# A change to a kernel

A Trainium2 kernel in raw Bass. Each change is traced through the code before it is run; then its result is given, and at the end why.

## The inputs

From the reference program:

~~~python
D_MODEL = 1024
BATCH = 1
SEQ = 512
DEPTH = 1
CONV_DIM = D_MODEL
CONV_KERNEL = 31
SSM_EXPAND = 2
SSM_DIM = SSM_EXPAND * D_MODEL
SSM_HEAD_DIM = 64
SSM_HEADS = SSM_DIM // SSM_HEAD_DIM
SSM_GROUPS = 4
SSM_STATE = 128
SSM_CONV = 4
SSM_CHUNK = 128
SSM_BC = 2 * SSM_GROUPS * SSM_STATE
FFN_DIM = 2816
FFN_CONV = 3
DN_ALPHA = (2 * DEPTH) ** 0.25
DN_BETA = (8 * DEPTH) ** -0.25
LN_EPS = 1e-5
RMS_EPS = 1e-5
IN_SIZES = (2 * CONV_DIM, SSM_DIM, SSM_DIM + SSM_BC, SSM_HEADS, D_MODEL, D_MODEL)
IN_DIM = sum(IN_SIZES)
DEPTH_2 = 2
N_META = 16
MIX_WIDTH = D_MODEL
ATTN_WIDTH = MIX_WIDTH // 2
CONV_WIDTH = MIX_WIDTH - ATTN_WIDTH
HEAD_DIM = 64
N_Q_HEADS = ATTN_WIDTH // HEAD_DIM
N_KV_HEADS = 2
GROUP = N_Q_HEADS // N_KV_HEADS
KV_WIDTH = N_KV_HEADS * HEAD_DIM
CONV_GROUPS = 8
CONV_K = 3
WINDOW = 128
BLOCK = 128
LEAD_PAD = BLOCK - N_META
ROPE_THETA = 500000.0
ROT_DIM = HEAD_DIM // 4
D_FF = 4 * D_MODEL
IN_WIDTH = ATTN_WIDTH + 2 * KV_WIDTH + 3 * CONV_WIDTH
def setup_inputs(seed=0):
    out = dict(first_inputs(seed))
    for name, value in second_inputs(seed + 1).items():
        if name != "x":
            out[name + "_2"] = value
    return out
def setup_inputs(seed=0):
    import zlib
    import numpy as np
    out = dict(_drawn_inputs(seed))
    spreads = {}
    factors = {'conv_dw_b': 4.177,
     'conv_ln_g': 3.74,
     'conv_ln_b': 7.72,
     'ssm_conv_b': 6.191,
     'ssm_d': 6.994,
     'ssm_norm_w': 3.715,
     'ffn_dw_b': 6.411,
     'sinks_2': 8.0}
    for name, (base, spread) in spreads.items():
        noise = np.random.default_rng([zlib.crc32(name.encode()), seed]).standard_normal(out[name].shape)
        drawn = base * np.exp(spread * noise) if base else spread * noise
        out[name] = __import__('jax').numpy.asarray(drawn.astype(out[name].dtype))
    for name, factor in factors.items():
        out[name] = (out[name] * factor).astype(out[name].dtype)
    return out
~~~

## The kernel

This version passes the check below. Parts that the changes do not touch are left out, as marked.

~~~python
import math
from contextlib import ExitStack
import numpy as np
import concourse.bass as bass
from concourse import mybir
F32 = mybir.dt.float32
F32R = mybir.dt.float32r
ALU = mybir.AluOpType
ACT = mybir.ActivationFunctionType
AX_X = mybir.AxisListType.X
P = 128
D = 1024
KD = D // P
T = 512
SSM = 2 * D
HEADS, HEAD_P = SSM // 64, 64
GROUPS, STATE, CHUNK = 4, 128, 128
CHUNKS = T // CHUNK
GH = HEADS // GROUPS
GP = GH // 2
# ... lines 21 to 26 stand in the diff
LAYERS = 2
META = 16
L = T + META
HALF = L // 2
WIN = 128
# ... lines 32 to 39 left out
NEG = -1.0e30
# ... lines 41 to 48 left out
def make_plan():
    plan, u, z = {}, 0, 0
    first = [("dt", 1, 1, KD), ("xbc", XBCT // 2, 2, KD), ("z_glu", 4 * GROUPS, 2, KD),
# ... lines 52 to 56 left out
    for name, n, nm, nk in first + [(f"{a}_{l}", n, nm, nk) for l in range(LAYERS) for a, n, nm, nk in layer]:
# ... lines 58 to 61 left out
PLAN, UNITS = make_plan()
COLS = {}
def _place_cols():
    at = 0
    for name, n in [("ln_in_g", KD), ("ln_in_b", KD), ("conv_w", KD * TAPS), ("conv_b", KD), ("conv_ln_g", KD),
# ... lines 67 to 76 left out
CONST1 = {"ident": 0, "ones": 128, "causal": 256, "last": 384}
# ... lines 78 to 80 left out
def build(nc, xT, metaT, wstream, cols_d, heads_d, const1_d, const2_d, acs_d, outT):
    ctx = ExitStack()
    with ctx:
        sems = {}
        def sem(name):
            sems[name] = ctx.enter_context(nc.semaphore(name))
            return sems[name]
# ... lines 88 to 102 left out
        def at(name, off, n, dt=F32, parts=P):
            assert R + off + 4 * n <= R_END, (name, R + off + 4 * n - R_END)
            return nc.alloc_sbuf_tensor_at(name, [parts, n], dt, offset=R + off)
        TB = 4 * T
        H0 = (R_END - R - 4 * KD * L) // 32 * 32
        x_in = at("x_in", 32 * TB, KD * T)
        xbc = at("xbc", 0, XBCT * T)
        ssd0 = 24 * TB
        xdt = at("xdt", ssd0, 4 * T)
        xds = at("xds", ssd0 + 4 * TB, 3 * T)
        st = at("st", ssd0 + 7 * TB, 3 * T)
        b_slot = at("b_slot", ssd0 + 10 * TB, T)
        bt_sb = at("bt_sb", ssd0 + 11 * TB, T)
        acs_b = [at(f"acs_b{s}", ssd0 + (12 + s) * TB, T) for s in range(2)]
        m_slot = [at(f"m_slot{s}", ssd0 + (14 + s) * TB, T) for s in range(2)]
        c_slot = [at(f"c_slot{s}", ssd0 + (16 + s) * TB, T) for s in range(2)]
        x_slot = c_slot
        tok = at("tok", ssd0 + 18 * TB, 256)
        ends = at("ends", ssd0 + 18 * TB + 1024, 256)
        zs = [at(f"zs{j}", ssd0 + (19 + j) * TB, T) for j in range(GP)]
        dtt = [at(f"dtt{s}", ssd0 + (23 + s) * TB, T, parts=32) for s in range(8)]
        heads = at("heads", ssd0 + 31 * TB, 8, parts=32)
        yn_lo = at("yn_lo", 0, XT * T, F32R)
        yn_hi = at("yn_hi", 16 * TB, XT * T, F32R)
        VW = T + TAPS - 1
        v0 = ssd0 + 23 * TB
        vpad = at("vpad", v0, KD * VW)
        vo0 = v0 + 4 * KD * VW + (-4 * KD * VW) % 64
        vout = at("vout", vo0, KD * T)
        t0 = ssd0 + 16 * TB
        rst4 = sumsq = at("sumsq", t0, 4 * T)
        ysq = [at(f"ysq{s}", t0 + (4 + s) * TB, T) for s in range(2)]
# ... lines 135 to 140 stand in the diff
        clo = at("clo", 0, KD * T, F32R)
        mixhi = at("mixhi", 24 * TB, KD * T, F32R)
        mixlo = at("mixlo", v0, KD * T, F32R)
        res1 = at("res1", vo0, KD * T)
        fhi = at("fhi", 0, FT * T, F32R)
        flo = at("flo", FT * TB, FT * T, F32R)
        fg = [[at(f"fg{s}{m}", (2 * FT + 2 * s + m) * TB, T) for m in range(2)] for s in range(2)]
        res2 = at("res2", (2 * FT + 4) * TB, KD * T)
        assert (2 * FT + 4 + KD) * TB <= H0
# ... lines 150 to 183 left out
        def bank(b, n=512, off=0, parts=P):
            return PS[0:parts, b * 512 + off:b * 512 + off + n]
# ... lines 186 to 189 left out
        def col(name, k):
            a = COLS[name][0]
            if isinstance(k, int):
                return cols[:, a + k:a + k + 1]
            return cols[:, bass.ds(k + a, 1)]
        def cut(t, start, n):
            return t[:, start:start + n] if isinstance(start, int) else t[:, bass.ds(start, n)]
        ident, ones = const1[:, 0:128], const1[:, 128:256]
        causal, last_row = const1[:, 256:384], const1[:, 384:512]
# ... lines 199 to 208 left out
        def norm_sems(name, what="pe act dve hi lo"):
            return {a: sem(f"{name}_{a}") for a in what.split()}
        def after(eng, counter, value):
            eng.wait_ge(counter.sem, value + counter.base)
        n_in, n_conv, n_1, n_2 = ({a: Counter(s) for a, s in norm_sems(name).items()}
# ... lines 214 to 225 stand in the diff
        y_normed, yhi_ok, ylo_ok = sem("y_normed"), sem("yhi_ok"), sem("ylo_ok")
        xin_ok, vout_ok = sem("xin_ok"), sem("vout_ok")
        mix_ok, mixhi_ok, mixlo_ok = sem("mix_ok"), sem("mixhi_ok"), sem("mixlo_ok")
        r1_ok, r2_ok = sem("r1_ok"), sem("r2_ok")
        fa_ok, ft_ok, fs_ok, ff_ok, fhi_ok, flo_ok = (sem(a) for a in ("ffn_acc", "ffn_tap0", "ffn_silu", "ffn_prod",
# ... lines 231 to 248 left out
        def hold(eng, s, value, who):
            if isinstance(s, Counter):
                s, value = s.sem, value + s.base
            if isinstance(value, int):
                assert value >= 0
                if value > 0:
                    eng.wait_ge(s, value)
            else:
                eng.wait_ge(s, value)
                eng.sem_inc(turn[who])
        def unit_loop(eng, stage, body, tail=0):
            pairs = (stage.n - tail) // 2
            if pairs > 0:
                with eng.Fori(0, pairs) as i:
# ... lines 263 to 267 left out
        def _(sp):
# ... lines 269 to 274 left out
            with sp.Fori(1, UNITS // 2) as i:
                for s in range(2):
                    sp.wait_ge(lo_ready, 2 * i + s - 1)
                    sp.dma_start(raw[s][:, :], wstream[bass.ds(2 * i + s, 1)].rearrange("a p n -> (a p) n")
                                 ).then_inc(raw_in[s], 16)
            for u in range(UNITS // 2 * 2, UNITS):
# ... lines 281 to 283 left out
            sp.dma_start(outT, hres[:, :].rearrange("p (k t) -> p k t", k=KD)[:, :, META:L]).then_inc(out_done, 16)
            sp.wait_ge(out_done, 16)
        @block.gpsimd
        def _(pool):
            def low(s, value):
# ... lines 289 to 299 stand in the diff
                wh, wl = whi[wslot][:, blk * P:(blk + 1) * P], wlo[wslot][:, blk * P:(blk + 1) * P]
                n = len(out)
                for o, h in zip(out, hi):
                    nc.tensor.matmul(o, wh, h, start=first, stop=False)
                for o, h in zip(out, lo):
# ... lines 305 to 311 left out
            def tile(stage, hi, lo, width, parts, s, m, ks, bank0=0):
                slot = stage.slot(s)
                out = [bank(bank0 + slot * 2 * parts + m * parts + h, width) for h in range(parts)]
                for k in ks:
                    cs = [k * width * parts + h * width for h in range(parts)]
                    mm = passes(out, slot, m * stage.nk + k, [hi[:, c:c + width] for c in cs],
                                [lo[:, c:c + width] for c in cs], k == 0, k == stage.nk - 1)
                if ks[-1] == stage.nk - 1:
                    mm.then_inc(tile0_done if m < stage.nm - 1 else unit_done, 1)
            def linear(stage, hi, lo, width, parts=1, ready=None, together=0, hooks=None):
# ... lines 322 to 350 left out
                if straight // 2 < stage.n // 2:
                    with pe.Fori(straight // 2, stage.n // 2) as i:
# ... lines 353 to 379 left out
            for j, t in enumerate((dtt[6], dtt[5])):
                for c in range(CHUNKS):
# ... lines 382 to 385 left out
            nc.tensor.matmul(bank(5, 128), last_row, tok[:, 0:128], start=True, stop=True).then_inc(end_ps, 1)
            pe.wait_ge(ends_ok, 1)
            stage = PLAN["z_glu"]
            with pe.Fori(0, GROUPS) as g:
# ... lines 390 to 393 left out
                def x_transposes(j):
                    hold(pe, x_ok, g * GP + (j + 1), "pe")
                    hold(pe, xdt_ok, g * GP + max(j - 1, 0), "pe")
                    for c in range(CHUNKS):
                        mm = nc.tensor.transpose(bank(j % 2, P, c * P), x_slot[j % 2][:, c * P:(c + 1) * P], ident)
                    mm.then_inc(xt_ps, 1)
                def head(q):
                    j, hh = q // 2, q % 2
                    if hh == 0:
                        hold(pe, y_ok, g * GP + max(j - 1, 0), "pe")
                    hold(pe, mc_ok, g * GH + (q + 1), "pe")
                    for c in range(CHUNKS):
                        o = PS[64 * hh:64 * hh + 64, (j % 2) * 512 + c * P:(j % 2) * 512 + (c + 1) * P]
                        mm = nc.tensor.matmul(o, xdt[:, c * T + q * 64:c * T + q * 64 + 64],
                                              m_slot[hh][:, c * P:(c + 1) * P], start=True, stop=(c == 0))
                        if c:
                            mm = nc.tensor.matmul(o, st[:, (c - 1) * T + q * 64:(c - 1) * T + q * 64 + 64],
                                                  c_slot[hh][:, c * P:(c + 1) * P], start=False, stop=True)
                    mm.then_inc(y_mm, 1)
                hold(pe, b_ok, g + 1, "pe")
                hold(pe, st_ok, g, "pe")
# ... lines 415 to 421 stand in the diff
                mm.then_inc(cb_ps, 1)
                z_glu(0, 0)
                hold(pe, y_ok, g * GP, "pe")
                x_transposes(0)
# ... lines 426 to 430 left out
                hold(pe, xds_ok, g + 1, "pe")
                hold(pe, bt_ok, g + 1, "pe")
                for c in range(CHUNKS - 1):
                    mm = nc.tensor.matmul(bank(c), bt_sb[:, c * P:(c + 1) * P], xds[:, c * T:(c + 1) * T],
                                          start=True, stop=True)
                mm.then_inc(st_ps, 1)
                z_glu(1, 1)
                hold(pe, st_ok, g + 1, "pe")
                head(0)
                head(1)
                z_glu(2, 0)
                head(2)
                head(3)
                z_glu(2, 1)
                head(4)
# ... lines 446 to 453 stand in the diff
                pe.wait_ge(v_ok, KD)
                for g in range(GROUPS):
                    mm = nc.tensor.matmul(bank(4 + g), ones, sumsq[:, g * T:(g + 1) * T], start=True, stop=True)
                mm.then_inc(ss_ps, 1)
            def conv_variance():
                variance(n_conv)
            def conv_mean():
                pe.wait_ge(ss_std, GROUPS)
                mean(n_conv, vout_ok)
# ... lines 463 to 473 left out
            with pe.Fori(0, KD // 2) as i:
# ... lines 475 to 489 left out
            for l, y in enumerate(layers):
# ... lines 491 to 509 left out
                with pe.Fori(0, NB) as b:
# ... lines 511 to 535 left out
                with pe.Fori(0, NB) as b:
# ... lines 537 to 554 left out
        def _(act):
# ... lines 556 to 559 left out
            def split_next(stage, i, s):
                if isinstance(i, int) and stage.u0 + 2 * i + s + 2 >= UNITS:
# ... lines 562 to 572 left out
            def ln_squares(n, src):
                for k in range(KD):
# ... lines 575 to 577 left out
                    nc.scalar.activation(sq1[k % 2][:, :], src[:, k * T:(k + 1) * T], ACT.Square).then_inc(n["act"].sem, 1)
            def ln_std(n):
                after(act, n["pe"], KD + 1)
                nc.scalar.activation(std[:, 0:T], bank(6), ACT.Sqrt, bias=col("eps5", 0), scale=1.0 / D
                                     ).then_inc(n["act"].sem, 1)
            def ln_out(n, src, g, b, func, dst, hi, tiles=range(KD)):
                for k in tiles:
                    after(act, n["dve"], KD + k + 1)
                    nc.scalar.activation(dst(k), src[:, k * T:(k + 1) * T], func, bias=col(b, k), scale=col(g, k))
# ... lines 587 to 591 left out
            def squares(n, tile, nk, ready=None, value=None):
# ... lines 593 to 599 left out
                nc.scalar.activation(split2(std[:, :]), wide(6), ACT.Sqrt, bias=col("eps6", 0),
                                     scale=1.0 / (nk * P)).then_inc(n["act"].sem, 1)
            def highs(n, nk, first):
                for k in range(nk):
                    after(act, n["dve"], k + 1)
                    nc.scalar.activation(ahi[:, (first + k) * L:(first + k + 1) * L], nv[k % 2][:, :], ACT.Copy
# ... lines 606 to 614 left out
            nc.scalar.activation(dtt[0][:, :], bank(0, parts=32), ACT.Identity, bias=heads[:, 0:1]
# ... lines 616 to 618 left out
            nc.scalar.activation(heads[:, 2:3], heads[:, 1:2], ACT.Exp)
            drain()
            nc.scalar.activation(dtt[2][:, :], dtt[1][:, :], ACT.Exp, scale=-1.0).then_inc(dt_exp, 1)
            stage = PLAN["xbc"]
            def xbc_unit(i, s, slot):
                for m in range(2):
                    k = 4 * i + (2 * s + m)
                    nc.scalar.activation(cut(xbc, 2048 * i + (2 * s + m) * T, T), bank(2 * slot + m), ACT.Identity,
                                         bias=col("ssm_b", k), scale=col("ssm_w", 4 * k + 3)).then_inc(conv4_acc, 1)
                for m in range(2):
# ... lines 629 to 632 left out
                    tile = cut(xbc, 2048 * i + (2 * s + m) * T, T)
# ... lines 634 to 639 left out
            nc.scalar.activation(tok[:, :], bank(4, 256), ACT.Copy).then_inc(dt_tok, 1)
            act.wait_ge(end_in, 1)
            nc.scalar.activation(ends[:, 0:128], ends[:, 0:128], ACT.Exp)
            nc.scalar.activation(ends[:, 128:256], bank(5, 128), ACT.Exp)
            drain().then_inc(ends_ok, 1)
            act.wait_ge(scratch_in, 32)
# ... lines 646 to 651 stand in the diff
                def x_copy(j):
                    if j < 2:
                        hold(act, y_mm, g * GH, "act")
                    else:
                        hold(act, xt_ps, g * GP + (j - 1), "act")
                    nc.scalar.activation(x_slot[j % 2][:, :], cut(xbc, g * (GP * T) + j * T, T), ACT.Copy
                                         ).then_inc(x_ok, 1)
                def z_unit(u):
                    slot = stage.slot(0)
                    split_next(stage, 2 * g + u // 2, 0)
                    hold(act, yg_ok, g * GP, "act")
# ... lines 663 to 665 left out
                    drain().then_inc(zs_ok, 1)
                def glu_unit(u):
                    slot = stage.slot(1)
                    split_next(stage, 2 * g + u // 2, 1)
                    hold(act, v_ok, 2 * g, "act")
# ... lines 671 to 678 stand in the diff
                                  .partition_broadcast(P)).then_inc(acs_in[s], 16)
                x_copy(0)
                x_copy(1)
                hold(act, bt_ps, g + 1, "act")
                hold(act, st_ps, g, "act")
                nc.scalar.activation(bt_sb[:, 0:384], bank(2, 384), ACT.Copy).then_inc(bt_ok, 1)
# ... lines 685 to 698 stand in the diff
            with act.Fori(0, XT // 2) as i:
                for m in range(2):
                    hold(act, ysq_sum, 2 * i, "act")
                    nc.scalar.activation(ysq[m][:, :], cut(xbc, 2 * T * i + m * T, T), ACT.Square).then_inc(ysq_ok, 1)
            def gate(stage, u, dst):
# ... lines 704 to 708 left out
            def y_high(tiles):
                for k in tiles:
# ... lines 711 to 717 left out
            for g in range(GROUPS):
                nc.scalar.activation(rst4[:, g * T:(g + 1) * T], bank(4 + g), ACT.Sqrt, bias=col("eps5", 0),
                                     scale=1.0 / (GP * P)).then_inc(ss_std, 1)
# ... lines 721 to 727 left out
            conv_out = (vout, "conv_ln_g", "conv_ln_b", ACT.Silu, lambda k: vout[:, k * T:(k + 1) * T], chi)
            gate(stage, 0, ga)
            gate(stage, 1, ga)
            ln_squares(n_conv, vout)
# ... lines 732 to 736 left out
            def mix_unit(i, s, slot):
                for m in range(2):
                    hold(act, mix_ok, 4 * i + (2 * s + m + 1), "act")
                    c = 2048 * i + (2 * s + m) * T
                    nc.scalar.activation(cut(mixhi, c, T), cut(gb, c, T), ACT.Copy).then_inc(mixhi_ok, 1)
# ... lines 742 to 747 left out
            def up_unit(i, s, slot):
                for m in range(2):
                    k = 2 * i + (s + m * FT)
                    hold(act, flo_ok, 2 * i, "act")
                    nc.scalar.activation(fg[s][m][:, :], bank(2 * slot + m), ACT.Identity, bias=col("ffn_b", k),
                                         scale=col("ffn_w", 3 * k + 2)).then_inc(fa_ok, 1)
# ... lines 754 to 756 left out
                nc.scalar.activation(cut(fhi, 2 * T * i + s * T, T), fg[s][1][:, :], ACT.Copy).then_inc(fhi_ok, 1)
# ... lines 758 to 767 left out
            for l, y in enumerate(layers):
# ... lines 769 to 803 left out
                with act.Fori(0, NB) as b:
                    hold(act, y["o_ps"], 2 * b, "act")
                    nc.scalar.activation(q_slot[:, :].rearrange("p (j t) -> p j t", j=4),
                                         qpad[:, :].rearrange("p (j t) -> p j t", j=4)[:, :, bass.ds(b * WIN, WIN)],
                                         ACT.Copy)
                    nc.scalar.activation(k_slot[:, :], cut(kpad, b * WIN, 2 * WIN), ACT.Copy)
                    nc.scalar.activation(v_slot[:, :], cut(vtok, b * WIN, 2 * WIN), ACT.Copy)
                    drain().then_inc(y["slot_ok"].sem, 1)
                    for z in range(2):
                        hold(act, y["neg_ok"], 2 * b + (z + 1), "act")
                        for j in range(4):
                            p = sc[z][:, j * 256:(j + 1) * 256]
                            nc.scalar.activation(p, p, ACT.Exp, bias=small[:, 8 * z + j:8 * z + j + 1],
                                                 accum_out=small[:, 16 + 8 * z + j:17 + 8 * z + j])
                        nc.scalar.activation(small[:, 32 + 8 * z:36 + 8 * z], small[:, 32 + 8 * z:36 + 8 * z], ACT.Exp)
# ... lines 819 to 829 left out
                nc.scalar.activation(small[:, 48:48 + NB], small[:, 48:48 + NB], ACT.Sqrt, bias=col("eps6", 0),
                                     scale=1.0 / 512).then_inc(y["astd_ok"].sem, 1)
                with act.Fori(0, NB) as b:
                    hold(act, y["yt_ps"], b + 1, "act")
                    nc.scalar.activation(ya[:, :].rearrange("p (j t) -> p j t", j=4)[:, :, bass.ds(b * WIN, WIN)],
# ... lines 835 to 853 left out
                for h in range(2):
                    stage = PLAN[f"up{h}_{l}"]
                    rl_ok, f_ok, f2hi_ok, f2lo_ok = (y[f"{a}{h}"] for a in ("rl_ok", "f_ok", "f2hi_ok", "f2lo_ok"))
                    def up_body(i, s, slot):
                        for m in range(2):
                            hold(act, f2lo_ok, 4 * i, "act")
                            o = nc.scalar.activation(split2(rl[2 * s + m][:, :]), wide(slot * 4 + 2 * m), ACT.Relu)
                            o.then_inc(rl_ok.sem if m == 0 else psum_free[slot], 1)
                        for m in range(2):
                            hold(act, f_ok, 4 * i + (2 * s + m + 1), "act")
                            nc.scalar.activation(cut(f2hi, 4 * L * i + (2 * s + m) * L, L), rl[2 * s + m][:, :], ACT.Copy
# ... lines 865 to 869 left out
                    tail = 2 if stage.u0 + stage.n == UNITS else 0
# ... lines 871 to 877 left out
        def _(dve):
            drain = nc.vector.drain
            v = nc.vector
            def tap(acc, ps, w, sh, n=T):
                return v.scalar_tensor_tensor(acc[:, sh:n], ps[:, 0:n - sh], w, acc[:, sh:n], ALU.mult, ALU.add)
            def layer_norm(n, src, hi, lo):
                after(dve, n["pe"], 1)
                for k in range(KD):
                    t = src[:, k * T:(k + 1) * T]
                    v.scalar_tensor_tensor(t, bank(4), -1.0 / D, t, ALU.mult, ALU.add).then_inc(n["dve"].sem, 1)
# ... lines 888 to 890 left out
                def low(k):
                    after(dve, n["hi"], k + 1)
                    c = slice(k * T, (k + 1) * T)
                    v.tensor_tensor(lo[:, c], src[:, c], hi[:, c].bitcast(F32), ALU.subtract).then_inc(n["lo"].sem, 1)
                for k in range(KD):
                    t = src[:, k * T:(k + 1) * T]
                    v.tensor_tensor(t, t, rstd[:, 0:T], ALU.mult).then_inc(n["dve"].sem, 1)
                    if hi is not None and k >= 2:
                        low(k - 2)
                if hi is not None:
                    low(KD - 2)
                    low(KD - 1)
            def add_up(tile, done):
                drain()
                v.tensor_tensor(acc1[:, :], acc1[:, :], tile, ALU.add).then_inc(done, 1)
            def lows(n, k, first):
                after(dve, n["hi"], k + 1)
                c = slice((first + k) * L, (first + k + 1) * L)
                v.tensor_tensor(alo[:, c], nv[k % 2][:, :], ahi[:, c].bitcast(F32), ALU.subtract).then_inc(n["lo"].sem, 1)
            def scaled(n, tile, nk, g, first, by_row=True):
# ... lines 911 to 914 left out
                for k in range(nk):
                    if k >= 2:
                        drain()
                    if by_row:
                        v.scalar_tensor_tensor(nv[k % 2][:, :], tile(k), col(g, k), rstd[:, :], ALU.mult, ALU.mult
                                               ).then_inc(n["dve"].sem, 1)
                    else:
                        v.tensor_scalar(nv[k % 2][:, :], tile(k), col(g, k), None, ALU.mult).then_inc(n["dve"].sem, 1)
                    if k >= 1:
                        lows(n, k - 1, first)
                lows(n, nk - 1, first)
            def residual(n, g):
# ... lines 927 to 929 left out
                for k in range(KD):
                    t = zres[:, k * L:(k + 1) * L]
                    v.scalar_tensor_tensor(t, t, col(g, k), rstd[:, :], ALU.mult, ALU.mult)
                drain()
                for k in range(KD):
                    t, h = zres[:, k * L:(k + 1) * L], hres[:, k * L:(k + 1) * L]
                    v.tensor_tensor(h, h, t, ALU.add).then_inc(n["dve"].sem, 1)
# ... lines 937 to 939 left out
            for k in range(KD):
                add_up(x_in[:, k * T:(k + 1) * T], xin_ok)
# ... lines 942 to 944 left out
            v.tensor_scalar(r_[:, :], e_[:, :], 2.0, None, ALU.add)
# ... lines 946 to 953 left out
            for d in (13, 11, 9, 7, 5, 3):
                drain()
                v.scalar_tensor_tensor(q_[:, :], q_[:, :], 1.0 / d, s2[:, :], ALU.add, ALU.mult)
            drain()
            v.scalar_tensor_tensor(q_[:, :], q_[:, :], 1.0, s_[:, :], ALU.add, ALU.mult)
            v.tensor_scalar(x_[:, :], x_[:, :], 0.0, None, ALU.max)
            drain()
            v.scalar_tensor_tensor(dt_[:, :], q_[:, :], 2.0, x_[:, :], ALU.mult, ALU.add).then_inc(dt_ready, 1)
# ... lines 962 to 964 left out
            for c in range(CHUNKS):
                cs = slice(c * CHUNK, (c + 1) * CHUNK)
                o = v.tensor_tensor_scan(acs[:, cs], const1[0:32, 128:256], r_[:, cs], 0.0, ALU.mult, ALU.add)
            o.then_inc(dt_ready, 1)
            stage = PLAN["xbc"]
            def xbc_unit(i, s):
                slot = stage.slot(s)
                for m in range(2):
# ... lines 973 to 975 left out
                    for w in (2, 1, 0):
                        sh = 3 - w
                        o = v.scalar_tensor_tensor(cut(xbc, c + sh, T - sh), bank(2 * slot + m, T - sh),
                                                   col("ssm_w", 4 * k + w), cut(xbc, c + sh, T - sh),
                                                   ALU.mult, ALU.add)
                        if w:
                            drain()
                    o.then_inc(conv4_tap if m == 0 else psum_free[slot], 1)
            unit_loop(dve, stage, xbc_unit)
            dve.wait_ge(end_ps, 1)
# ... lines 986 to 1006 stand in the diff
                    hold(dve, xt_ps, g * GP + (j + 1), "dve")
                    for hh in range(2):
                        o = v.tensor_tensor(
                            xdt3[:, :, j * P + hh * 64:j * P + (hh + 1) * 64],
                            bank(j % 2).rearrange("p (c n) -> p c n", c=CHUNKS)[:, :, hh * 64:(hh + 1) * 64],
                            tok[:, 128:256].rearrange("p (c h) -> p c h", c=CHUNKS)[:, :, bass.ds(g * GH + (2 * j + hh), 1)]
                            .to_broadcast([P, CHUNKS, HEAD_P]), ALU.mult)
                    o.then_inc(xdt_ok, 1)
                drain()
                for c in range(CHUNKS - 1):
                    o = v.tensor_tensor(xds[:, c * T:(c + 1) * T].rearrange("p (h n) -> p h n", h=GH),
                                        xdt[:, c * T:(c + 1) * T].rearrange("p (h n) -> p h n", h=GH),
# ... lines 1019 to 1024 stand in the diff
                    drain()
                    v.tensor_tensor(st[:, c * T:(c + 1) * T].rearrange("p (h n) -> p h n", h=GH),
                                    st[:, (c - 1) * T:c * T].rearrange("p (h n) -> p h n", h=GH),
                                    ends[:, bass.ds(g * GH + (128 + c * 32), GH)].unsqueeze(2)
                                    .to_broadcast([P, GH, HEAD_P]), ALU.mult)
# ... lines 1030 to 1045 stand in the diff
                    v.scalar_tensor_tensor(t, t, col("ssm_d", g * GP + j), bank(j % 2), ALU.mult, ALU.add
                                           ).then_inc(y_ok, 1)
                    hold(dve, zs_ok, 2 * g + (j // 2 + 1), "dve")
                    drain()
                    v.tensor_tensor(t, t, zs[j][:, :], ALU.mult).then_inc(yg_ok, 1)
                def glu(h):
                    slot = stage.slot(1)
                    hold(dve, sig_ok, 2 * g + (h + 1), "dve")
# ... lines 1054 to 1074 stand in the diff
                dve.wait_ge(acs_in[s], 16 * (HEADS // 2 + 1))
            with dve.Fori(0, GROUPS) as g:
                acc = cut(sumsq, T * g, T)
                for j in range(GP):
                    hold(dve, ysq_ok, GP * g + (j + 1), "dve")
                    if j == 0:
                        v.tensor_copy(acc, ysq[0][:, :]).then_inc(ysq_sum, 1)
# ... lines 1082 to 1089 stand in the diff
            drain()
            def y_low(k):
                dve.wait_ge(yhi_ok, k + 1)
                c = slice(k * T, (k + 1) * T)
                v.tensor_tensor(yn_lo[:, c], xbc[:, c], yn_hi[:, c].bitcast(F32), ALU.subtract).then_inc(ylo_ok, 1)
            for k in range(XT):
                c = slice(k * T, (k + 1) * T)
                v.scalar_tensor_tensor(xbc[:, c], xbc[:, c], col("ssm_norm", k), rst4[:, k // GP * T:(k // GP + 1) * T],
# ... lines 1098 to 1101 left out
            y_low(XT - 1)
            stage_s = PLAN["ssm_out"]
            def ssm_out_unit(i, s):
                slot = stage_s.slot(s)
                u = 2 * i + s
# ... lines 1107 to 1114 stand in the diff
            stage_c = PLAN["conv_out"]
            def mix_unit(i, s):
                slot = stage_c.slot(s)
                g = stage_c.u0 + s + 1
                for m in range(2):
# ... lines 1120 to 1124 left out
                    o = v.tensor_tensor(cut(ga, c, T), cut(ga, c, T), bank(2 * slot + m), ALU.mult)
# ... lines 1126 to 1128 left out
                    v.tensor_tensor(cut(gb, c, T), cut(gb, c, T), cut(ga, c, T), ALU.add).then_inc(mix_ok, 1)
                for m in range(2):
                    c = 2048 * i + (2 * s + m) * T
                    hold(dve, mixhi_ok, 4 * i + (2 * s + m + 1), "dve")
                    v.tensor_tensor(cut(mixlo, c, T), cut(gb, c, T), cut(mixhi, c, T).bitcast(F32), ALU.subtract
# ... lines 1134 to 1136 left out
            def w_o_unit(i, s):
                slot = stage_w.slot(s)
                for m in range(2):
# ... lines 1140 to 1144 left out
                    o = v.scalar_tensor_tensor(cut(res1, c, T), cut(ahi, c, T).bitcast(F32), ALPHA,
                                               bank(2 * slot + m), ALU.mult, ALU.add)
# ... lines 1147 to 1149 left out
                    v.scalar_tensor_tensor(cut(res1, c, T), cut(alo, c, T).bitcast(F32), ALPHA, cut(res1, c, T),
                                           ALU.mult, ALU.add)
                    add_up(cut(res1, c, T), r1_ok)
# ... lines 1153 to 1156 left out
            def up_unit(i, s):
                slot = stage_u.slot(s)
                for m in range(2):
                    k = 2 * i + (s + m * FT)
                    hold(dve, fa_ok, 4 * i + (2 * s + m + 1), "dve")
                    tap(fg[s][m], bank(2 * slot + m), col("ffn_w", 3 * k + 1), 1)
                    drain()
                    tap(fg[s][m], bank(2 * slot + m), col("ffn_w", 3 * k), 2).then_inc(
# ... lines 1165 to 1170 left out
                v.tensor_tensor(cut(flo, c, T), fg[s][1][:, :], cut(fhi, c, T).bitcast(F32), ALU.subtract
# ... lines 1172 to 1175 left out
            with dve.Fori(0, KD // 2) as i:
                for t in range(2):
                    c = 2 * T * i + t * T
                    hold(dve, unit_done, 4 * i + (stage_d.u0 + 2 * t + 2), "dve")
                    v.scalar_tensor_tensor(cut(res2, c, T), cut(ahi, c, T).bitcast(F32), ALPHA, bank(2 * t),
                                           ALU.mult, ALU.add).then_inc(psum_free[0], 1)
                    drain().then_inc(psum_free[1], 1)
                    v.scalar_tensor_tensor(cut(res2, c, T), cut(alo, c, T).bitcast(F32), ALPHA, cut(res2, c, T),
                                           ALU.mult, ALU.add)
                    add_up(cut(res2, c, T), r2_ok)
            layer_norm(n_2, res2, None, None)
            for l, y in enumerate(layers):
# ... lines 1188 to 1201 left out
                for u in range(3, 9):
# ... lines 1203 to 1205 left out
                    if u < 7:
# ... lines 1207 to 1212 left out
                        acc = yconv[:, j * L:(j + 1) * L]
                        v.tensor_scalar(acc, up_[:, 0:L], col(w2, 3 * j), None, ALU.mult)
                        for w in (1, 2):
                            drain()
                            v.scalar_tensor_tensor(acc, up_[:, w:w + L], col(w2, 3 * j + w), acc, ALU.mult, ALU.add)
                    else:
                        drain()
                        for m in range(2):
# ... lines 1221 to 1225 left out
                            acc = split2(yconv[:, j * L:(j + 1) * L])
                            o = v.tensor_tensor(acc, acc, b[m], ALU.mult)
# ... lines 1228 to 1231 left out
                for j in range(5):
# ... lines 1233 to 1239 left out
                    v.tensor_tensor(dst, rot[:, 0:L], rot[:, L:2 * L], ALU.add).then_inc(y["rope_ok"].sem, 1)
                sinks = f"sinks_{l}"
                with dve.Fori(0, NB) as b:
                    for z in range(2):
# ... lines 1244 to 1247 left out
                        v.scalar_tensor_tensor(
                            s3, PS[:, 2 * z * 512:(2 * z + 2) * 512].rearrange("p (j k) -> p j k", j=4), 0.125,
                            cut(const2, b * 256 + CONST2["mask"], 256).unsqueeze(1).to_broadcast([P, 4, 256]),
# ... lines 1251 to 1261 left out
                    for z in range(2):
                        den = small[:, 16 + 8 * z:20 + 8 * z]
                        hold(dve, y["p_ok"], 2 * b + (z + 1), "dve")
                        v.tensor_tensor(den, den, small[:, 32 + 8 * z:36 + 8 * z], ALU.add)
                        drain()
                        v.reciprocal(den, den)
                    for z in range(2):
# ... lines 1269 to 1271 left out
                        o3 = cut(y_tok, b * 512, 512).rearrange("p (j n) -> p j n", j=4)[:, :, 64 * z:64 * z + 64]
                        v.tensor_tensor(o3, bank(2 * z, 256).rearrange("p (j n) -> p j n", j=4),
                                        den.unsqueeze(2).to_broadcast([P, 4, 64]), ALU.mult).then_inc(y["o_ok"].sem, 1)
# ... lines 1275 to 1277 left out
                with dve.Fori(0, NB) as b:
                    hold(dve, y["yt_ps"], b, "dve")
                    v.tensor_scalar(y_n[:, :], cut(y_tok, b * 512, 512), cut(small, b + 56, 1), None, ALU.mult
# ... lines 1281 to 1289 left out
                for h in range(2):
                    stage = PLAN[f"up{h}_{l}"]
                    rl_ok, f_ok, f2hi_ok, f2lo_ok = (y[f"{a}{h}"] for a in ("rl_ok", "f_ok", "f2hi_ok", "f2lo_ok"))
                    def up_body(i, s):
# ... lines 1294 to 1301 left out
                        for m in range(2):
                            c = 4 * L * i + (2 * s + m) * L
                            hold(dve, f2hi_ok, 4 * i + (2 * s + m + 1), "dve")
                            v.tensor_tensor(cut(f2lo, c, L), rl[2 * s + m][:, :], cut(f2hi, c, L).bitcast(F32),
                                            ALU.subtract).then_inc(f2lo_ok.sem, 1)
# ... lines 1307 to 1309 left out
                def down_body(i, s):
                    slot = stage.slot(s)
                    hold(dve, unit_done, 2 * i + (stage.u0 + s + 1), "dve")
                    t = cut(zres, 2 * L * i + s * L, L)
                    v.tensor_tensor(split2(t), split2(t), wide(slot * 4), ALU.add).then_inc(psum_free[slot], 1)
# ... lines 1315 to 1318 left out
def _tiles(v):
    return np.asarray(v, np.float32).reshape(-1, P).T
# ... lines 1321 to 1323 left out
def _stream(i):
    s = np.zeros((UNITS, P, 16, P), np.float32)
    def put(stage, u, tiles):
        for n, b in enumerate(tiles):
            s[PLAN[stage].u0 + u, :, n, :] = b
    w_in = i["w_in"][0]
    o = np.cumsum([0, 2 * D, SSM, XBC, HEADS, D, D])
    glu, z, xbc = (_blocks(w_in[:, o[j]:o[j + 1]]) for j in range(3))
    gate_a, gate_b = (_blocks(w_in[:, o[j]:o[j + 1]]) for j in (4, 5))
    dt = np.zeros((D, P), np.float32)
# ... lines 1334 to 1358 left out
    for l in range(LAYERS):
        w = i["w_in_2"][l]
        q = w[:, 0:512].reshape(D, 2, 4, 64).transpose(0, 2, 1, 3).reshape(D, 512)
        w = _blocks(np.concatenate([q, w[:, 512:]], axis=1))
# ... lines 1363 to 1365 left out
        pairs(f"out_{l}", _blocks(np.concatenate([a, w[512:]], axis=0)))
# ... lines 1367 to 1370 left out
    return s.reshape(UNITS, P, UNIT)
def _columns(i):
# ... lines 1373 to 1375 left out
    c = {
        "ln_in_g": _tiles(i["ln_in_g"]), "ln_in_b": _tiles(i["ln_in_b"]), "conv_w": taps(i["conv_dw_w"][0]),
        "conv_b": _tiles(i["conv_dw_b"][0]), "conv_ln_g": _tiles(i["conv_ln_g"][0]),
        "conv_ln_b": _tiles(i["conv_ln_b"][0]), "ssm_w": taps(i["ssm_conv_w"][0]), "ssm_b": _tiles(i["ssm_conv_b"][0]),
        "ssm_d": _tiles(np.repeat(i["ssm_d"][0], HEAD_P)), "ssm_norm": _tiles(i["ssm_norm_w"][0]),
        "ln1_g": _tiles(i["ln1_g"][0]), "ln1_b": _tiles(i["ln1_b"][0]), "ffn_w": taps(i["ffn_dw_w"][0]),
        "ffn_b": _tiles(i["ffn_dw_b"][0]), "ln2_g": _tiles(i["ln2_g"][0]), "ln2_b": _tiles(i["ln2_b"][0]),
        "eps5": np.full((P, 1), 1e-5, np.float32), "eps6": np.full((P, 1), 1e-6, np.float32),
    }
    for l in range(LAYERS):
# ... lines 1386 to 1392 left out
        c[f"sinks_{l}"] = np.broadcast_to(i["sinks_2"][l].reshape(1, QH), (P, QH))
    return np.ascontiguousarray(np.concatenate([c[n] for n in COLS], axis=1))
def _constants():
    c1 = np.zeros((P, N1), np.float32)
# ... lines 1397 to 1403 stand in the diff
    half = ROT // 2
    inv = np.power(np.float32(THETA), -np.arange(0, ROT, 2, dtype=np.float32) / np.float32(ROT)).astype(np.float32)
    ang = (np.arange(L, dtype=np.float32)[:, None] * inv[None, :]).astype(np.float32)
    for h in range(2):
        for r in range(half):
# ... lines 1409 to 1411 left out
            cos[a] = cos[b] = np.cos(ang[:, r])
            sin[a] = sin[b] = np.sin(ang[:, r])
    c2[:, CONST2["cos"]:CONST2["cos"] + L] = cos
    c2[:, CONST2["sin"]:CONST2["sin"] + L] = sin
    kk = np.arange(2 * WIN)[None, :]
    for b in range(NB):
        key = b * WIN + kk
        ok = (kk <= s + WIN) & (kk > s) & (key >= WIN + LEAD)
        c2[:, CONST2["mask"] + b * 256:CONST2["mask"] + (b + 1) * 256] = np.where(ok, 0.0, NEG)
    return c1, c2
def kernel(**inputs):
    import concourse.bacc as _bacc
    from concourse.bass_utils import run_bass_kernel_spmd as _run
    i = {k: np.asarray(v) for k, v in inputs.items()}
    nc = _bacc.Bacc("TRN2", target_bir_lowering=False, num_devices=1, dynamic_dma_scratch_size=1024)
    c1, c2 = _constants()
    arrays = {
        "x_t": np.ascontiguousarray(i["x"][0].T.reshape(KD, P, T).transpose(1, 0, 2)),
        "meta_t": np.ascontiguousarray(i["meta_tokens_2"].T.reshape(KD, P, META).transpose(1, 0, 2)),
        "weights": _stream(i),
        "columns": _columns(i),
        "head_params": np.ascontiguousarray(np.stack([i["ssm_dt_bias"][0], i["ssm_a_log"][0]], axis=1)),
        "const1": c1,
# ... lines 1435 to 1442 left out
    o = np.asarray(r.results[0]["out_t"])
    return np.ascontiguousarray(o.transpose(2, 1, 0).reshape(1, T, D))
~~~

## The check

Each version is built for the chip and then run in the instruction-level simulator with its race detector on. The run must end, and the outputs must be finite and agree with the reference within bounds. A version can fail by a data race, a semaphore race, a deadlock, NaN or inf, wrong values, a read of memory that it has not written, or a refusal by the build. The simulator fills memory that was never written with NaN and refuses most reads of bytes that still belong to an earlier tile.

## Change 1, to the kernel above

~~~diff
--- before.py
+++ after.py
@@ -21,6 +21,7 @@
 XBC = SSM + 2 * GROUPS * STATE
 XT, BT0, CT0, XBCT = SSM // P, SSM // P, SSM // P + GROUPS, XBC // P
 TAPS = 31
+T1, T2 = 24, 4
 FFN = 2816
 FT = FFN // P
 ALPHA = 2.0 ** 0.25
@@ -135,6 +136,7 @@
         sq1 = ysq
         acc1 = at("acc1", t0 + 6 * TB, T)
         sig = [mu, std]
+        cbm = at("cbm", vo0 + 8 * TB, T)
         gb = at("gb", ssd0 + 8 * TB, KD * T)
         ga = at("ga", 8 * TB, KD * T)
         chi = at("chi", 16 * TB, KD * T, F32R)
@@ -214,12 +216,13 @@
                                   for name in ("ln_in", "ln_conv", "ln1", "ln2"))
         dt_exp, dt_ready, dt_ps, dt_tok, end_ps, end_in, ends_ok = (
             sem(a) for a in ("dt_exp", "dt_ready", "dt_tok_ps", "dt_tok", "end_ps", "end_in", "ends_ok"))
+        neg_tok = sem("neg_tok")
         conv4_acc, conv4_tap, conv4_out = sem("conv4_acc"), sem("conv4_tap"), sem("conv4_out")
         scratch_in = sem("acs_stored")
         acs_in = [sem(f"acs_in{s}") for s in range(2)]
-        (b_ok, bt_ps, bt_ok, cb_ps, x_ok, xt_ps, xdt_ok, xds_ok, st_ps, st_ok, seg_ok, exp_ok, mc_ok, y_mm, y_ok) = (
+        (b_ok, bt_ps, bt_ok, cb_ps, x_ok, xt_ps, xdt_ok, xds_ok, st_ps, st_ok, cbm_ok, exp_ok, mc_ok, y_mm, y_ok) = (
             sem(a) for a in ("b_ok", "bt_ps", "bt_ok", "cb_ps", "x_ok", "xt_ps", "xdt_ok", "xds_ok", "st_ps",
-                             "st_ok", "seg_ok", "exp_ok", "mc_ok", "y_mm", "y_ok"))
+                             "st_ok", "cbm_ok", "exp_ok", "mc_ok", "y_mm", "y_ok"))
         sig_ok, v_ok = sem("sig_ok"), sem("glu_used")
         zs_ok, yg_ok, ysq_ok, ysq_sum = sem("zs_ok"), sem("yg_ok"), sem("ysq_ok"), sem("ysq_sum")
         ss_ps, ss_std, ss_rstd = sem("ss_ps"), sem("ss_std"), sem("ss_rstd")
@@ -289,11 +292,15 @@
                 hold(pool, hi_ready, value, "pool")
                 nc.gpsimd.tensor_tensor(wlo[s][:, :], raw[s][:, :], whi[s][:, :].bitcast(F32),
                                         ALU.subtract).then_inc(lo_ready, 1)
-            with pool.Fori(0, UNITS // 2) as i:
-                for s in range(2):
-                    low(s, 2 * i + s + 1)
-            for u in range(UNITS // 2 * 2, UNITS):
-                low(u % 2, u + 1)
+            def lows(first, end):
+                if first % 2:
+                    low(1, first + 1)
+                with pool.Fori((first + 1) // 2, end // 2) as i:
+                    for s in range(2):
+                        low(s, 2 * i + s + 1)
+                if end % 2:
+                    low(0, end)
+            lows(0, UNITS)
         @block.tensor
         def _(pe):
             def passes(out, wslot, blk, hi, lo, first, last):
@@ -415,7 +422,7 @@
                 for c in range(CHUNKS - 1):
                     mm = nc.tensor.transpose(bank(2, P, c * P), b_slot[:, c * P:(c + 1) * P], ident)
                 mm.then_inc(bt_ps, 1)
-                hold(pe, mc_ok, g * GH, "pe")
+                hold(pe, cbm_ok, g, "pe")
                 for c in range(CHUNKS):
                     mm = nc.tensor.matmul(bank(3, P, c * P), b_slot[:, c * P:(c + 1) * P],
                                           cut(xbc, g * T + (CT0 * T + c * P), P), start=True, stop=True)
@@ -446,8 +453,8 @@
                 head(5)
                 z_glu(3, 0)
                 head(6)
+                head(7)
                 z_glu(3, 1)
-                head(7)
             pe.wait_ge(y_ok, XT)
             def group_sums():
                 pe.wait_ge(ysq_sum, XT)
@@ -646,6 +653,7 @@
             for s in range(2):
                 act.dma_start(acs_b[s][:, :], acs_d[s, :].partition_broadcast(P)).then_inc(acs_in[s], 16)
             stage = PLAN["z_glu"]
+            act.wait_ge(neg_tok, 1)
             with act.Fori(0, GROUPS) as g:
                 hold(act, cb_ps, g, "act")
                 nc.scalar.activation(b_slot[:, :], cut(xbc, g * T + BT0 * T, T), ACT.Copy).then_inc(b_ok, 1)
@@ -671,8 +679,15 @@
                     nc.scalar.activation(sig[u // 2][:, 0:T], bank(4 + 2 * slot + 1), ACT.Sigmoid).then_inc(sig_ok, 1)
                 def head(q):
                     s = q % 2
-                    hold(act, seg_ok, g * GH + (q + 1), "act")
-                    nc.scalar.activation(m_slot[s][:, :], m_slot[s][:, :], ACT.Exp)
+                    hold(act, acs_in[s], 16 * (GH // 2) * g + 16 * (q // 2 + 1), "act")
+                    if q == 0:
+                        hold(act, xt_ps, g * GP + GP, "act")
+                    if q >= 2:
+                        hold(act, y_mm, g * GH + (q - 1), "act")
+                    for c in range(CHUNKS):
+                        cs = slice(c * CHUNK, (c + 1) * CHUNK)
+                        nc.scalar.activation(m_slot[s][:, cs], acs_b[s][:, cs], ACT.Exp,
+                                             bias=tok[:, bass.ds(g * GH + (c * 32 + q), 1)])
                     nc.scalar.activation(c_slot[s][:, :], acs_b[s][:, :], ACT.Exp)
                     drain().then_inc(exp_ok, 1)
                     act.dma_start(acs_b[s][:, :], acs_d[bass.ds(g * GH + (q + 2), 1), :].rearrange("a t -> (a t)")
@@ -685,14 +700,15 @@
                 x_copy(2)
                 x_copy(3)
                 z_unit(0)
+                head(0)
+                head(1)
                 glu_unit(1)
-                for q in range(4):
+                for q in range(2, 6):
                     head(q)
                 z_unit(2)
-                for q in range(4, 7):
-                    head(q)
+                head(6)
+                head(7)
                 glu_unit(3)
-                head(7)
             for s in range(2):
                 act.wait_ge(acs_in[s], 16 * (HEADS // 2 + 1))
             act.wait_ge(yg_ok, XT)
@@ -986,21 +1002,23 @@
             v.scalar_tensor_tensor(ends[:, 0:128], tok[:, 0:128], -1.0, bank(5, 128), ALU.mult, ALU.add
                                    ).then_inc(end_in, 1)
             dve.wait_ge(ends_ok, 1)
+            drain()
+            v.tensor_scalar(tok[:, 0:128], tok[:, 0:128], -1.0, None, ALU.mult).then_inc(neg_tok, 1)
             dve.wait_ge(conv4_out, XBCT)
             dve.wait_ge(scratch_in, 32)
             v3 = vpad[:, :].rearrange("p (k t) -> p k t", k=KD)
             v.memset(v3[:, :, 0:TAPS - 1], 0.0)
             stage = PLAN["z_glu"]
-            T1, T2 = 24, 5
-            def long_taps(u, a, b):
+            def long_taps(tiles, a, b):
                 for w in range(a, b):
-                    src, acc = cut(vpad, u * VW + w, T), cut(vout, u * T, T)
-                    wc = col("conv_w", u * TAPS + w)
                     drain()
-                    if w == 0:
-                        v.tensor_scalar(acc, src, wc, col("conv_b", u), ALU.mult, ALU.add)
-                    else:
-                        v.scalar_tensor_tensor(acc, src, wc, acc, ALU.mult, ALU.add)
+                    for u in tiles:
+                        src, acc = cut(vpad, u * VW + w, T), cut(vout, u * T, T)
+                        wc = col("conv_w", u * TAPS + w)
+                        if w == 0:
+                            v.tensor_scalar(acc, src, wc, col("conv_b", u), ALU.mult, ALU.add)
+                        else:
+                            v.scalar_tensor_tensor(acc, src, wc, acc, ALU.mult, ALU.add)
             with dve.Fori(0, GROUPS) as g:
                 xdt3 = xdt[:, :].rearrange("p (c n) -> p c n", c=CHUNKS)
                 for j in range(GP):
@@ -1019,6 +1037,10 @@
                                         ends[:, bass.ds(g * GH + c * 32, GH)].unsqueeze(2).to_broadcast([P, GH, HEAD_P]),
                                         ALU.mult)
                 o.then_inc(xds_ok, 1)
+                hold(dve, cb_ps, g + 1, "dve")
+                v.tensor_tensor(cbm[:, :].rearrange("p (c t) -> p c t", c=CHUNKS),
+                                bank(3).rearrange("p (c t) -> p c t", c=CHUNKS),
+                                causal.unsqueeze(1).to_broadcast([P, CHUNKS, P]), ALU.mult).then_inc(cbm_ok, 1)
                 hold(dve, st_ps, g + 1, "dve")
                 v.tensor_copy(st[:, 0:T], bank(0))
                 for c in range(1, CHUNKS - 1):
@@ -1030,16 +1052,6 @@
                     drain()
                     o = v.tensor_tensor(st[:, c * T:(c + 1) * T], st[:, c * T:(c + 1) * T], bank(c), ALU.add)
                 o.then_inc(st_ok, 1)
-                def segment(q):
-                    s = q % 2
-                    hold(dve, acs_in[s], 16 * (GH // 2) * g + 16 * (q // 2 + 1), "dve")
-                    hold(dve, y_mm, g * GH + max(q - 1, 0), "dve")
-                    for c in range(CHUNKS):
-                        cs = slice(c * CHUNK, (c + 1) * CHUNK)
-                        o = v.scalar_tensor_tensor(m_slot[s][:, cs], acs_b[s][:, cs],
-                                                   tok[:, bass.ds(g * GH + (c * 32 + q), 1)], causal,
-                                                   ALU.subtract, ALU.min)
-                    o.then_inc(seg_ok, 1)
                 def y_out(j):
                     hold(dve, y_mm, g * GH + 2 * (j + 1), "dve")
                     t = cut(xbc, g * (GP * T) + j * T, T)
@@ -1054,21 +1066,17 @@
                     v.tensor_tensor(cut(vpad, 2 * VW * g + (h * VW + TAPS - 1), T), bank(4 + 2 * slot), sig[h][:, 0:T],
                                     ALU.mult).then_inc(psum_free[slot], 1)
                     drain().then_inc(v_ok, 1)
-                segment(0)
                 for q in range(GH):
                     s = q % 2
-                    if q + 1 < GH:
-                        segment(q + 1)
-                    if q == 0:
-                        hold(dve, cb_ps, g + 1, "dve")
                     hold(dve, exp_ok, g * GH + (q + 1), "dve")
                     v.tensor_tensor(c_slot[s][:, :], c_slot[s][:, :], cut(xbc, g * T + CT0 * T, T), ALU.mult)
-                    v.tensor_tensor(m_slot[s][:, :], m_slot[s][:, :], bank(3), ALU.mult).then_inc(mc_ok, 1)
+                    v.scalar_tensor_tensor(m_slot[s][:, :], m_slot[s][:, :], 1.0, cbm[:, :], ALU.min, ALU.mult
+                                           ).then_inc(mc_ok, 1)
                     if q == 0:
                         glu(0)
                     elif q % 2 == 0:
                         y_out(q // 2 - 1)
-                    long_taps(2 * g, q * T1 // GH, (q + 1) * T1 // GH)
+                    long_taps([2 * g], q * T1 // GH, (q + 1) * T1 // GH)
                 y_out(GP - 1)
                 glu(1)
             for s in range(2):
@@ -1082,8 +1090,7 @@
                     else:
                         drain()
                         v.tensor_tensor(acc, acc, ysq[j % 2][:, :], ALU.add).then_inc(ysq_sum, 1)
-            with dve.Fori(0, KD // 2) as i:
-                long_taps(2 * i + 1, 0, T2)
+            long_taps(range(1, KD, 2), 0, T2)
             for g in range(GROUPS):
                 dve.wait_ge(ss_std, g + 1)
                 v.reciprocal(rst4[:, g * T:(g + 1) * T], rst4[:, g * T:(g + 1) * T])
@@ -1107,8 +1114,15 @@
                 hold(dve, unit_done, u + (stage_s.u0 + 1), "dve")
                 t = cut(gb, u * T, T)
                 v.tensor_tensor(t, t, bank(2 * slot), ALU.mult).then_inc(psum_free[slot], 1)
-                long_taps(u, T2 if s else T1, TAPS)
-                add_up(cut(vout, u * T, T), vout_ok)
+                pair = [2 * i, 2 * i + 1]
+                if s == 0:
+                    long_taps(pair[1:], T2, TT)
+                else:
+                    for w in range(TT, TAPS):
+                        long_taps(pair if w >= T1 else pair[1:], w, w + 1)
+                    for k in pair:
+                        add_up(cut(vout, k * T, T), vout_ok)
+            TT = (T2 + TAPS + T1) // 3
             v.memset(acc1[:, :], 0.0)
             unit_loop(dve, stage_s, ssm_out_unit)
             layer_norm(n_conv, vout, chi, clo)
@@ -1397,7 +1411,7 @@
     c1[:, 0:128] = np.eye(P)
     c1[:, 128:256] = 1.0
     s, t = np.arange(P)[:, None], np.arange(P)[None, :]
-    c1[:, 256:384] = np.where(t >= s, 0.0, NEG)
+    c1[:, 256:384] = t >= s
     c1[P - 1, 384:512] = 1.0
     c2 = np.zeros((P, N2), np.float32)
     cos, sin = np.ones((P, L), np.float32), np.zeros((P, L), np.float32)
~~~

### Trace

1. Hunks in order.
 - Globals `T1, T2 = 24, 4`; T2 was 5.
 - New SBUF `cbm` at `vo0 + 8 * TB`, T fp32.
 - Semaphores: `neg_tok` added, `seg_ok` replaced by `cbm_ok`.
 - Pool: loop rewritten as `lows(0, UNITS)`.
 - PE: the wait before writing bank 3 becomes `cbm_ok >= g`; `head(7)` moves ahead of `z_glu(3, 1)`.
 - ACT: waits `neg_tok`; `head` makes the exponential itself from `acs_b` with bias `tok`; heads 0 and 1 move before `glu_unit(1)`, and head 7 before `glu_unit(3)`.
 - DVE: negates `tok[:, 0:128]`, forms `cbm` from bank 3, loses `segment`, uses min/mult for M, and spreads `long_taps` over tile lists with a new split `TT`.
 - Constant `causal` becomes 1/0.

2. Space for `cbm`. TB = 2048 and ssd0 = 24 TB, so v0 = 47 TB = 96256. VW = 542 and 4·8·542 = 17344 = 271·64, so the pad is 0 and vo0 = 113600. `vout` fills 16384 bytes to 129984, and `cbm` covers 129984 to 132032. The printed assert `(2 * FT + 4 + KD) * TB <= H0` gives H0 ≥ 114688, and with 4·KD·L = 16896 it proves R_END − R ≥ 131584, which is 448 bytes short of proving the fit. R and R_END are in left-out lines, so the total cannot be formed. The printed z_glu buffers end at or below 129984, so no visible live tensor overlaps `cbm`. What a left-out line may place there cannot be told.

3. Negated tok. DVE reads `tok[:, 0:128]` for `ends`, increments `end_in`, then waits `ends_ok`, which ACT raises only after `end_in`. PE's `last_row` matmul on `tok` precedes `end_ps`, already waited on by DVE. The in-place multiply therefore follows every printed reader. ACT waits `neg_tok >= 1` before its loop, and nothing between DVE's `ends_ok` wait and the multiply needs ACT's loop. No cycle arises here.

4. Do ACT writes to `m_slot` and `c_slot` meet old readers? For q ≥ 2, `hold(act, y_mm, g * GH + (q - 1))`: at g=0, q=2 it needs 1, which is head(0) finished, the last reader of slot 0. At q=7 it needs 6, head(5). For q=0 and 1 of group g, `x_copy(0)` has already held `y_mm` at g·8. `c_slot` is also `x_slot`, read by the transposes; q=0 holds `xt_ps` at 4g+4, all four transposes. DVE's in-place updates come after `exp_ok`. The slots are ordered.

5. Removed waits in `segment`: `acs_in` and `y_mm` on DVE. `acs_b` is now read by ACT alone, which takes over the `acs_in` wait: g=0, q=0 needs 16; q=6 needs 64; g=3, q=7 needs 16·4·3+64 = 256. The refill is issued after `drain().then_inc(exp_ok, 1)`, and the next head on that slot waits for it, so one DMA per semaphore is in flight. The final wait of 16·17 = 272 is kept.

6. Bank 3. PE writes four column blocks and raises `cb_ps`; DVE waits g+1, reads the bank into `cbm`, and raises `cbm_ok`; PE's next write waits for g. The old `mc_ok` wait of g·GH is still met earlier on PE by head(7), which held g·GH for the previous group. The banks next to it, 0 to 2 and 4 to 7, are separate. The VectorE operation has only one PSUM input, as the Trainium skill's PSUM page requires.

7. Does the new order deadlock? PE in a group: cb, z_glu and transposes, st matmuls, z_glu(1,1), heads 0 and 1, z_glu(2,0), heads 2 and 3, z_glu(2,1), heads 4 and 5, z_glu(3,0), heads 6 and 7, z_glu(3,1). (A few of these lines are left out.)
 ACT heads 0 and 1 need transposes and DMAs only. DVE q=0 takes exp 1, raises mc 1, and glu(0) waits for ACT's glu_unit(1), whose unit ends before head(0) on PE. ACT head(2) needs y_mm 1, which follows mc 1, raised before glu(0).
 Middle: ACT head(5) needs y_mm 4, PE head(3), mc 4, exp 4; those are earlier. PE head(4) needs y_ok 1 from y_out(0) at q=2, which needs `zs_ok` 1 from z_unit(0).
 End: z_unit(2) needs unit 2, complete after head(3). ACT head(7) needs y_mm 6, with PE heads 4 and 5 earlier. y_out(2) at q=6 needs zs_ok 2, before ACT head(6). glu_unit(3) comes after head(7) on both ACT and PE, and DVE's glu(1) is last. Every chain ends.

8. Values. Formerly exp(min(acs_t − acs_s, mask)). Now exp is unmasked, then `1.0, cbm, ALU.min, ALU.mult`. For t ≥ s the exponent is at most zero, so min changes nothing beyond rounding. For t < s it is positive, and a fast-decaying head over 128 tokens may pass fp32's range, giving inf in `m_slot`. Does that reach an output? min(inf, 1) = 1 and `cbm` is finite CB times 0, so the product is 0 before PE reads it. The inf is transient; the stated check concerns outputs. A stricter inspection of intermediates would matter, and the drawn decay rates are not printed. The causal matrix has row s and column t, matching the bank from `b_slot` chunks against C.

9. `cbm` reuse on DVE: written, then the st steps with `drain()` before the q loop reads it; the next group's write follows the last read in the same FIFO with drains between. `causal.unsqueeze(1).to_broadcast` has the same form as the mask operand in attention. The activation bias `tok[:, bass.ds(...)]` is a [P,1] operand like `col`.

10. Taps. TT = (4+31+24)//3 = 19. Even tile 2g gets w = 0..23 in group g, three per head, starting after glu(0) writes its vpad tile and drains. Odd tiles get 0..3 after the loops. In ssm_out pair i: s=0 gives the odd tile 4..18; s=1 gives it 19..30 and the even tile 24..30. Each is complete once. `drain()` stands before each w, and tiles within a w are distinct. `add_up` raises `vout_ok` twice per pair, 8 in all, with its own drain. `TT` is assigned before `unit_loop` calls the body.

11. Pool: first = 0 skips the odd start, the loop covers UNITS//2 pairs, and an odd end runs `low(0, UNITS)`, the same as before. Other uses of `causal` in left-out lines cannot be seen; the only printed one was `segment`.

12. Weighing: the riskiest new access is ACT's early write of `c_slot[0]` over `x_slot[0]`, closed by `hold(act, xt_ps, g * GP + GP, "act")`. Left over are the unproved fit of `cbm` and the transient inf, bounded by `ALU.min` before use. No printed line leads to a failure, so a pass is the forecast.

Verdict before the run: it passes the check (chance of passing: 80 in 100).

### Result

The version produced NaN or inf.

~~~text
NonfiniteError: dt.float32@acs_b0_69_set:[[512, 128], [1, 128]]_acted has 1412 nonfinite elements, 8.6181640625%
~~~

## Trying a fix

Step 8 found it. The message's 128 by 128 pattern is one `CHUNKS` block of `acs_b0` under ACT's biased `ACT.Exp`; 1412 of 16384 results are nonfinite. The exponent needs a zero ceiling beforehand: negated `Relu` of `acs_s - acs_t` gives it on ACT, so the `neg_tok` negation must go.

~~~diff
--- before.py
+++ after.py
@@ -217,5 +217,4 @@
         dt_exp, dt_ready, dt_ps, dt_tok, end_ps, end_in, ends_ok = (
             sem(a) for a in ("dt_exp", "dt_ready", "dt_tok_ps", "dt_tok", "end_ps", "end_in", "ends_ok"))
-        neg_tok = sem("neg_tok")
         conv4_acc, conv4_tap, conv4_out = sem("conv4_acc"), sem("conv4_tap"), sem("conv4_out")
         scratch_in = sem("acs_stored")
@@ -654,5 +653,4 @@
                 act.dma_start(acs_b[s][:, :], acs_d[s, :].partition_broadcast(P)).then_inc(acs_in[s], 16)
             stage = PLAN["z_glu"]
-            act.wait_ge(neg_tok, 1)
             with act.Fori(0, GROUPS) as g:
                 hold(act, cb_ps, g, "act")
@@ -687,6 +685,8 @@
                     for c in range(CHUNKS):
                         cs = slice(c * CHUNK, (c + 1) * CHUNK)
-                        nc.scalar.activation(m_slot[s][:, cs], acs_b[s][:, cs], ACT.Exp,
-                                             bias=tok[:, bass.ds(g * GH + (c * 32 + q), 1)])
+                        nc.scalar.activation(m_slot[s][:, cs], acs_b[s][:, cs], ACT.Relu,
+                                             bias=tok[:, bass.ds(g * GH + (c * 32 + q), 1)], scale=-1.0)
+                    drain()
+                    nc.scalar.activation(m_slot[s][:, :], m_slot[s][:, :], ACT.Exp, scale=-1.0)
                     nc.scalar.activation(c_slot[s][:, :], acs_b[s][:, :], ACT.Exp)
                     drain().then_inc(exp_ok, 1)
@@ -1003,6 +1003,4 @@
                                    ).then_inc(end_in, 1)
             dve.wait_ge(ends_ok, 1)
-            drain()
-            v.tensor_scalar(tok[:, 0:128], tok[:, 0:128], -1.0, None, ALU.mult).then_inc(neg_tok, 1)
             dve.wait_ge(conv4_out, XBCT)
             dve.wait_ge(scratch_in, 32)
~~~

`Relu` of `tok - acs_b` is never negative, so the second activation's exponent is at most zero and its result at most one. Causal entries keep their value; the others become one and meet the zeros of `cbm`. ACT's `drain()` orders the in-place read, and `tok` keeps its value from before `ends_ok`. The remaining risk is a fault later in the new order or tap split, or an overlap of `cbm` with an unprinted tensor. Chance of passing: 86 in 100.

The patched version passed the check.

The pass confirms that, with the exponent bounded before `ACT.Exp`, no later fault in the change stops this check; the patched version was not run on a chip. The patch cures the overflow on ACT. It gives up the single biased `ACT.Exp` per block: to fill `m_slot`, each head now takes four `ACT.Relu` blocks, a `drain()` and one `ACT.Exp`. The `1.0` with `ALU.min` on DVE stays, now redundant. No printed line shows another place to mend.

## Why change 1 failed

The deciding rule comes from the message: a nonfinite value is refused in the result of the activation that produces it, whatever a later instruction would make of it. Before the change, `segment` protected these lines, taking `ALU.min` with 0 or `NEG` before the exponential.

On a chip, min(inf, 1) times a zero of `cbm` would give 0, so likely only the checker objects (not run).

The trace in hindsight. Step 8 reached the fault and then closed it: "The inf is transient; the stated check concerns outputs." That was assumed. The check asks for finite outputs, but it also lists NaN or inf as a failure of the version without limiting it to outputs. Step 12 repeated the error by calling the inf "bounded by `ALU.min` before use", which is true of the product and too late for the ACT result. Its claim that "No printed line leads to a failure" was therefore false as well: the printed biased `ACT.Exp` was the line that failed.

The printed code showed the danger. The removed `segment` took `ALU.subtract, ALU.min` before `ACT.Exp`, while the new order puts `ALU.min` after it. The decay rates are not printed, so the size of the exponent was not certain, but the removed bound deserved more weight than a remainder at 80 per cent.

The other doubt, the fit of `cbm` in step 2, came to nothing: the kernel built, `at` asserts the space, and the patched version passed with `cbm` where it was. The other recounted numbers (`TT` = 19, waits of 256 and 272) hold.

To carry over. When a change moves a mask or clamp from before an exponential to after it, evaluate the exponential over the masked-out elements too: under a checker that inspects each activation's result, an inf that a later min and multiply would remove already fails.
